# A change to a kernel

A Trainium2 kernel in raw Bass. Each change is traced through the code before it is run; then its result is given, and at the end why.

## The inputs

From the reference program:

~~~python
D_MODEL = 1024
BATCH = 1
SEQ = 1024
DEPTH = 1
DEC_BATCH = 1
DEC_SEQ = 32
PAST_LEN = 512
CHUNK = 64
N_META = 16
Q_BLOCK = 128
META_PAD = Q_BLOCK - N_META
RET_HEADS = 4
RET_QK_DIM = D_MODEL // 8
RET_V_DIM = D_MODEL // 4
RET_QK_W = RET_HEADS * RET_QK_DIM
RET_V_W = RET_HEADS * RET_V_DIM
FOX_HEADS = 8
FOX_DIM = D_MODEL // 8
FOX_W = FOX_HEADS * FOX_DIM
D_FF = 4 * D_MODEL
ROPE_BASE = 10000.0
EPS = 1e-6
NEG_INF = -1e30
IN_SIZES = (RET_QK_W, RET_QK_W, RET_V_W, RET_V_W, FOX_W, FOX_W, FOX_W, FOX_HEADS, D_MODEL, D_MODEL)
IN_W = 2 * RET_QK_W + 2 * RET_V_W + 3 * FOX_W + FOX_HEADS + 2 * D_MODEL
kernel_name = "hybrid_retention_fox_stream_step"
_drawn_inputs = setup_inputs
def setup_inputs(seed: int = 0) -> dict:
    key = jax.random.key(seed)
    ks = jax.random.split(key, 20)
    nrm = jax.random.normal
    x_prompt = nrm(ks[0], (BATCH, SEQ, D_MODEL), jnp.float32)
    x_sample = nrm(ks[1], (DEC_BATCH, DEC_SEQ, D_MODEL), jnp.float32)
    state_ret = 0.3 * nrm(ks[2], (DEPTH, DEC_BATCH, RET_HEADS, RET_QK_DIM, RET_V_DIM), jnp.float32)
    cache_fox_k = nrm(ks[3], (DEPTH, DEC_BATCH, PAST_LEN, FOX_HEADS, FOX_DIM), jnp.float32)
    cache_fox_v = nrm(ks[4], (DEPTH, DEC_BATCH, PAST_LEN, FOX_HEADS, FOX_DIM), jnp.float32)
    b_forget = jnp.linspace(1.0, 5.0, FOX_HEADS, dtype=jnp.float32)[None, :] + 0.1 * nrm(ks[5], (DEPTH, FOX_HEADS), jnp.float32)
    cache_fox_logf = jax.nn.log_sigmoid(
        b_forget[:, None, None, :] + 0.5 * nrm(ks[6], (DEPTH, DEC_BATCH, PAST_LEN, FOX_HEADS), jnp.float32))
    meta_tokens = nrm(ks[7], (N_META, D_MODEL), jnp.float32)
    norm1_g = 1.0 + 0.02 * nrm(ks[8], (DEPTH, D_MODEL), jnp.float32)
    w_in = nrm(ks[9], (DEPTH, D_MODEL, IN_W), jnp.float32) * D_MODEL ** -0.5
    q_norm_g = 1.0 + 0.02 * nrm(ks[10], (DEPTH, FOX_DIM), jnp.float32)
    k_norm_g = 1.0 + 0.02 * nrm(ks[11], (DEPTH, FOX_DIM), jnp.float32)
    ret_gn_g = 1.0 + 0.02 * nrm(ks[12], (DEPTH, RET_V_W), jnp.float32)
    w_ret_out = nrm(ks[13], (DEPTH, RET_V_W, D_MODEL), jnp.float32) * RET_V_W ** -0.5
    w_fox_out = nrm(ks[14], (DEPTH, FOX_W, D_MODEL), jnp.float32) * FOX_W ** -0.5
    w_o = nrm(ks[15], (DEPTH, D_MODEL, D_MODEL), jnp.float32) * D_MODEL ** -0.5
    norm2_g = 1.0 + 0.02 * nrm(ks[16], (DEPTH, D_MODEL), jnp.float32)
    w_ff1 = nrm(ks[17], (DEPTH, D_MODEL, D_FF), jnp.float32) * D_MODEL ** -0.5
    w_ff2 = nrm(ks[18], (DEPTH, D_FF, D_MODEL), jnp.float32) * D_FF ** -0.5
    return {"x_prompt": x_prompt, "x_sample": x_sample, "state_ret": state_ret,
            "cache_fox_k": cache_fox_k, "cache_fox_v": cache_fox_v, "cache_fox_logf": cache_fox_logf,
            "meta_tokens": meta_tokens, "norm1_g": norm1_g, "w_in": w_in, "b_forget": b_forget,
            "q_norm_g": q_norm_g, "k_norm_g": k_norm_g, "ret_gn_g": ret_gn_g,
            "w_ret_out": w_ret_out, "w_fox_out": w_fox_out, "w_o": w_o, "norm2_g": norm2_g,
            "w_ff1": w_ff1, "w_ff2": w_ff2}
def setup_inputs(seed=0):
    import zlib
    import numpy as np
    out = dict(_drawn_inputs(seed))
    spreads = {}
    factors = {'q_norm_g': 186.898, 'ret_gn_g': 22.17, 'norm2_g': 9.279}
    for name, (base, spread) in spreads.items():
        noise = np.random.default_rng([zlib.crc32(name.encode()), seed]).standard_normal(out[name].shape)
        drawn = base * np.exp(spread * noise) if base else spread * noise
        out[name] = __import__('jax').numpy.asarray(drawn.astype(out[name].dtype))
    for name, factor in factors.items():
        out[name] = (out[name] * factor).astype(out[name].dtype)
    return out
~~~

## The kernel

This version passes the check below. Parts that the changes do not touch are left out, as marked.

~~~python
from contextlib import ExitStack
import concourse.bass as bass
from concourse import mybir
F32 = mybir.dt.float32
F32R = mybir.dt.float32r
ALU = mybir.AluOpType
ACT = mybir.ActivationFunctionType
AX = mybir.AxisListType
P = 128
D = 1024
KC = D // P
SEQ = 1024
NT = SEQ // P
NS = 32
NM = 16
NPAST = 512
NC = NPAST // P
TOUT = SEQ + NS
TALL = TOUT + NM
TPAD = (NT + 1) * P
NQ = NT + 1
FH = 8
RH = 4
RV = 256
EPS = 1e-6
# ... lines 26 to 29 left out
NB = 2
MB = 6
def hybrid_step(nc, x_prompt, x_sample, state_ret, cache_k, cache_v, cache_logf, meta, norm1_g, w_in,
# ... lines 33 to 36 left out
    def sb(name, shape, dt=F32, stack=ctx):
        return stack.enter_context(nc.sbuf_tensor(name, shape, dt))
    def sem(name):
        return ctx.enter_context(nc.semaphore(name))
    def wait(eng, s, value):
        if not isinstance(value, int) or value > 0:
            eng.wait_ge(s, value)
    xp = x_prompt.rearrange("a t d -> (a t) d")
    xs = x_sample.rearrange("a t d -> (a t) d")
# ... lines 46 to 52 left out
    wout = w_o.rearrange("l (k p) n -> p (l k) n", p=P)
    wf1 = w_ff1.rearrange("l (k p) n -> p (l k) n", p=P)
    wf2 = w_ff2.rearrange("l (k p) n -> p (l k) n", p=P)
    yp = y_prompt.rearrange("a t d -> (a t) d")
    ys = y_sample.rearrange("a t d -> (a t) d")
# ... lines 58 to 65 left out
    def dram(name, shape, dt=F32):
        return nc.dram_tensor(name, shape, dt, kind="Internal").ap()
    pq = dram("q_rows", (NM + SEQ, D))
    sq = dram("q_rows_sample", (NS, D))
    prv = dram("rv_rows", (NM + SEQ, D))
    srv = dram("rv_rows_sample", (NS, D))
    rot = dram("rotated", (8, P, TALL))
    gates = dram("gates", (3 * KC, P, TOUT))
# ... lines 74 to 80 stand in the diff
    wh = sb("w_hi", [P, 4, UNIT], F32R)
    wl = sb("w_lo", [P, 4, UNIT], F32R)
    ident = sb("ident", [P, P])
# ... lines 84 to 89 stand in the diff
    bfT = sb("b_forget_col", [FH, 1])
    def arena(sizes):
        with ExitStack() as s:
            return [sb(n, shape, dt, s) for n, shape, dt in sizes]
    xt, xn, g1, xsq = arena([("x_rows", [P, NQ, D], F32), ("xn_rows", [P, 2, D], F32), ("norm1_bc", [P, D], F32), ("x_squares", [P, 2, D], F32)])
    lfc, cosT, sinT, gq, gk, cst, crow, lfr, ncum, _, junk, lf, _, rows = arena([
# ... lines 96 to 100 left out
    (stage, _, _, prob, qT, pT, kcT, rtmp, kT, qrow, mix, krow, kcrow, ncr, vrow, vmrow, vsrow, vcrow,
     fst, _, ncm) = arena([
# ... lines 103 to 109 left out
        ("fox_stage", [P, TOUT], F32), ("ret_loads", [P, 3848], F32), ("negc_masked", [P, TOUT], F32)])
    (_, mT, state, sTd, kd, qg, rvrow, rvm, rvs, yraw, bns, rgT, _, s0s, rqT, rkT, dec) = arena([
        ("stage_kept", [P, 2, TALL], F32), ("merged_T", [P, KC, TOUT], F32), ("ret_state", [P, RV], F32),
        ("scores_T", [P, 2, P], F32), ("k_decayed", [P, 2, P], F32), ("q_decayed", [P, 2, P], F32),
        ("rv_rows_sb", [P, NT, RV], F32), ("rv_rows_m", [NM, RV], F32), ("rv_rows_s", [NS, RV], F32),
# ... lines 115 to 129 stand in the diff
        ps = narrow.enter_context(nc.psum_tensor("ps_scores", [P, 3 * 512], F32))
        po = narrow.enter_context(nc.psum_tensor("ps_out", [P, 512], F32))
    pm = ctx.enter_context(nc.psum_tensor("ps_mlp", [P, MB, 512], F32))
    w_in_s = [sem(f"w_landed{i}") for i in range(2)]
    w_hi_s = sem("w_hi_ready")
    w_lo_s = sem("w_lo_ready")
    mm_done = sem("dense_done")
    bank_free = sem("dense_read")
# ... lines 138 to 141 left out
    a_ssq = sem("ssq_ready")
    a_root = sem("root_ready")
    v_norm = sem("rows_normed")
    t_done = [sem("turned0"), sem("turned1")]
    t_read = [sem("turn_read0"), sem("turn_read1")]
    a_hi = sem("act_hi_ready")
    a_lo = sem("act_lo_ready")
    T3 = [(0, 358), (358, 358), (716, 356)]
    O3 = [(0, 352), (352, 352), (704, 352)]
    class At:
        def __init__(self, first, step=0, i=None):
# ... lines 153 to 157 left out
        def mod(self, m):
            assert self.i is None or self.step % m == 0
            return self.first % m
        def times(self, m, plus=0):
            return At(self.first * m + plus, self.step * m, self.i).v
# ... lines 163 to 167 left out
    U_STRIP, N_STRIP = 1, 3
    U_TURN, N_TURN = U_STRIP + 2 * STRIPS, N_STRIP + NQ * STRIPS
    U_GB, N_GB = U_TURN + 3 * FH, N_TURN + 9 * FH
# ... lines 171 to 189 stand in the diff
        wait(sp, w_lo_s, (u - 1).v)
        k = src.shape[1]
        sp.dma_start(raw[:, u.mod(2), :].rearrange("p (k m) -> p k m", k=k), src).then_inc(w_in_s[u.mod(2)], 16)
    def split_hi(act, u, n):
        act.wait_ge(w_in_s[u.mod(2)], At(u.first // 2, u.step // 2, u.i).times(16, 16))
        wait(act, mm_done, n.v)
        nc.scalar.copy(wh[:, ring(u), :], raw[:, u.mod(2), :]).then_inc(w_hi_s, 1)
    def split_lo(dve, u):
        dve.wait_ge(w_hi_s, (u + 1).v)
        nc.vector.tensor_tensor(wl[:, ring(u), :], raw[:, u.mod(2), :], wh[:, ring(u), :],
# ... lines 200 to 206 stand in the diff
        for x in range(part * each, (part + 1) * each):
            k = x // 3
            lhs, rhs = ((b, hi), (a, lo), (a, hi))[x % 3]
            mm = nc.tensor.matmul(bank(n)[:, 0:w], lhs[:, k, m0:m0 + P], rhs[:, k, c:c + w],
                                  start=(x == 0), stop=(x == 3 * kc - 1))
        if part == parts - 1:
            mm.then_inc(mm_done, 1)
    def turned_step(pe, n, us, c, w, **kw):
        turned_piece(pe, n, us, c, w, 0, parts=1, **kw)
    def strip_step(pe, n, u, i):
        wait(pe, bank_free, (n - 1).v)
        for k in range(KC):
            us = (u + k // 4).mod(4)
            a, b = (x[:, us, 256 * (k % 4):256 * (k % 4) + 256] for x in (wh, wl))
            t = slice(i * P, i * P + P)
            for q, (lhs, rhs) in enumerate(((xh, b), (xl, a), (xh, a))):
                mm = nc.tensor.matmul(pd[:, n.mod(NB), 0:256], lhs[:, k, t], rhs,
                                      start=(k == 0 and q == 0), stop=(k == KC - 1 and q == 2))
        mm.then_inc(mm_done, 1)
    def link(dve, ins, chain):
        ins.then_inc(dch, 1)
        chain[0] = chain[0] + 1
        dve.wait_ge(dch, chain[0].v)
    def root_end(dve, w, scale, chain, c0=0):
        v, r, rr, e, t, o = (stat[:, x, c0:c0 + w] for x in (1, 2, 3, 4, 6, 5))
        link(dve, nc.vector.reciprocal(rr, r), chain)
        link(dve, nc.vector.tensor_tensor(e, rr, rr, ALU.mult), chain)
        link(dve, nc.vector.tensor_tensor(t, e, v, ALU.mult), chain)
        link(dve, nc.vector.tensor_scalar(e, t, -0.5, 1.5, ALU.mult, ALU.add), chain)
        link(dve, nc.vector.scalar_tensor_tensor(o, rr, scale, e, ALU.mult, ALU.mult), chain)
    def turn_rows_pe(pe, rows_ap, i, a_base, norm_base):
        pe.wait_ge(v_norm, norm_base + i + 1)
        for g in range(2):
            wait(pe, a_lo, a_base + max(2 * i + g - 1, 0))
            for c in range(4):
                mm = nc.tensor.transpose(pt[:, g, c * P:c * P + P],
                                         rows_ap[:, i % 2, (4 * g + c) * P:(4 * g + c + 1) * P], ident[:])
            mm.then_inc(t_done[g], 1)
# ... lines 245 to 248 left out
    def resplit_lo(dve, j, src, base):
        c, w = O3[j]
        for k in range(KC):
            dve.wait_ge(a_hi, base + KC * j + k + 1)
            nc.vector.tensor_tensor(xl[:, k, c:c + w], src[k][:, c:c + w], xh[:, k, c:c + w], ALU.subtract).then_inc(a_lo, 1)
        if j == 2:
            dve.wait_ge(a_lo, base + 3 * KC)
    def third_of(i):
        return min(2, (P * (i + 1) - 1) // O3[0][1])
    def third_last(j):
        return (O3[j][0] + O3[j][1] - 1) // P
    LAST_TURNS = [[[], [], []], [[0], [1], []], [[2], [3], [4]]]
    m_rows = [mT[:, k, :] for k in range(KC)]
# ... lines 262 to 264 left out
    def turn_rows_act(act, i, t_base):
        for g in range(2):
            act.wait_ge(t_done[g], t_base[g] + i + 1)
            nc.scalar.copy(act_cols(xh, i, g), pt[:, g, :].rearrange("p (c t) -> p c t", c=4)).then_inc(a_hi, 1)
    def turn_rows_dve(dve, i, h_base):
        for g in range(2):
            dve.wait_ge(a_hi, h_base + 2 * i + g + 1)
            nc.vector.tensor_tensor(act_cols(xl, i, g), pt[:, g, :].rearrange("p (c t) -> p c t", c=4),
                                    act_cols(xh, i, g), ALU.subtract).then_inc(a_lo, 1)
# ... lines 274 to 280 left out
                out.append((j, blocks[b:b + 4], len(out) % 2))
        out.append((NT, list(range(NC + 1)), len(out) % 2))
        return out
# ... lines 284 to 291 stand in the diff
        return [g for g in range(len(GROUPS)) if GROUPS[g][0] == j]
    NKEY = SEQ + NM
# ... lines 294 to 309 left out
    S_ROWS = slice(P - NS, P)
    def att_shape(j):
        return (slice(0, P), NM + P * (j + 1)) if j < NT else (S_ROWS, NPAST + NS)
    def read_group(eng_copy, g):
        j, blocks, bank = GROUPS[g]
# ... lines 315 to 357 left out
    r_v = sem("ret_var_ready")
# ... lines 359 to 362 left out
    r_sto = sem("ret_stored")
    f_in = sem("fox_landed"); ar_in = sem("ret_out_back")
    g_in = [sem("gate_landed0"), sem("gate_landed1")]
# ... lines 366 to 378 stand in the diff
    def _(sp):
        sp.dma_start(ident[:], c_ident).then_inc(const_in, 16)
        def load_xrows(i):
            sp.dma_start(xt[:, i, :], xp[i * P:(i + 1) * P, :]).then_inc(x_in[i], 16)
        for i in range(3):
            load_xrows(i)
        sp.dma_start(g1[:], norm1_g[0].partition_broadcast(P)).then_inc(const_in, 16)
# ... lines 386 to 403 left out
        for dst, src in ((crow[:], clf.rearrange("(c p) h -> p c h", p=P)), (gq[:], q_norm_g[0].partition_broadcast(P)),
                         (gk[:], k_norm_g[0].partition_broadcast(P)), (cosT[:], c_cos), (sinT[:], c_sin)):
# ... lines 406 to 453 left out
        def load_gate(x, kind):
            sp.wait_ge(bank_free, N_FOX + 3 * (x - 1))
            sp.dma_start(stage[:, x % 2, 0:TOUT], gates[3 * (x % 8) + kind]).then_inc(g_in[x % 2], 16)
# ... lines 457 to 459 left out
        def load_ret_v(r):
            c = slice(r * RV, r * RV + RV)
            for dst, src in ((rvrow[:], prv[NM:, c].rearrange("(i p) d -> p i d", p=P)), (rvm[:], prv[0:NM, c]),
                             (rvs[:], srv[:, c])):
                sp.dma_start(dst, src).then_inc(ld_rv, 16)
        def load_ret_gate(r):
            for dst, src in ((s0s[:], st_in[r]), (rgT[:, 0, :], gates[6 * r]), (rgT[:, 1, :], gates[6 * r + 3])):
                sp.dma_start(dst, src).then_inc(ld_s, 16)
        for x in range(2):
            branch_unit(x)
# ... lines 470 to 475 stand in the diff
        branch_unit(3)
        sp.wait_ge(stored, ST_GB)
        load_ret_gate(0)
        for r in range(RH):
# ... lines 480 to 506 left out
            if fox or r == 1:
                load_gate(x - 4, 2 if r < 3 else 1)
            if r + 1 < RH:
# ... lines 510 to 556 stand in the diff
        sp.wait_ge(stored, ST_RET)
        sp.wait_ge(r_sto, RH * 64)
# ... lines 559 to 564 stand in the diff
            else:
                pool.wait_ge(bank_free, (n + NQ).v)
            src = rows[:, s.mod(2)]
# ... lines 568 to 608 left out
        def ret_head(r, gb):
# ... lines 610 to 623 left out
            for e in range(2):
                pool.dma_start(row_of(retT, r, 2, e), rgT[:, e, :]).then_inc(r_sto, 16)
            pool.wait_ge(r_sto, r.times(64, 64))
            if gb:
                store_gb(3)
# ... lines 629 to 644 stand in the diff
        for i in range(4):
            turn_rows_pe(pe, xn, i, 0, 0)
        pe.wait_ge(w_lo_s, 2)
# ... lines 648 to 659 left out
        def logf_turns():
            pe.wait_ge(small_in, 80)
            for c in range(NC):
                mm = nc.tensor.transpose(pt[0:FH, 0, c * P:c * P + P], crow[:, c, :], ident[:])
            mm.then_inc(t_done[0], 1)
            pe.wait_ge(lf_ok, 1)
            for i in range(NQ):
                w = P if i < NT else NS + NM
                mm = nc.tensor.transpose(pt[0:w, 1, FH * i:FH * i + FH], lf[:, i * P:i * P + w], ident[0:FH, 0:FH])
# ... lines 669 to 677 left out
        def tgroup(h, g):
            j, blocks, bank = GROUPS[g]
# ... lines 680 to 783 left out
        def ret_head(r, fox):
# ... lines 785 to 799 left out
            for q, (e, tiles) in enumerate(RT_GROUPS):
                if q >= 2:
                    pe.wait_ge(r_tr, r.times(5, q - 1))
                for x, (ee, i, w) in enumerate(tiles):
                    mm = nc.tensor.transpose(pt[:, q % 2, P * x:P * x + w], yraw[0:w, i, ee * P:ee * P + P], ident[0:w, 0:w])
                mm.then_inc(r_t, 1)
                ret_piece(r, fox, 27 + q)
            for p in range(32, 36):
                ret_piece(r, fox, p)
# ... lines 809 to 828 stand in the diff
                pe.wait_ge(w_lo_s, g.times(8, U_MLP + q + 1))
            turned_step(pe, At(N_MLP + G_N * g.first + 3 * q + j, G_N * g.step, g.i), (U_MLP + q) % 4, c, w)
        def ff2(g, q, m, j, step):
# ... lines 832 to 839 stand in the diff
                pe.wait_ge(w_lo_s, g.times(8, U_MLP + 5 + q))
# ... lines 841 to 864 stand in the diff
                ff1(At(7), q, j)
        for j in range(3):
            pe.wait_ge(u_lo, 7 * 12 + 10 + j)
            for q in range(4):
                pe.wait_ge(w_lo_s, U_END - 3 + q)
# ... lines 870 to 877 left out
    def _(act):
# ... lines 879 to 969 left out
        def open_gate(x, i=None, step=0):
            act.wait_ge(g_in[x % 2], At(16 * (x // 2 + 1), 8 * step, i).v)
            nc.scalar.activation(stage[:, x % 2, 0:TOUT], stage[:, x % 2, 0:TOUT], ACT.Sigmoid).then_inc(g_ok, 1)
# ... lines 973 to 993 left out
        for j in range(3):
            act.wait_ge(mm_done, N_FOX - 2 + j)
            resplit_hi(j, m_rows)
        with act.Fori(0, 2) as i:
            ret_head(At(2, 1, i), True)
        act.wait_ge(ar_in, 16 * 6)
        act.wait_ge(r_tr, 5 * RH)
# ... lines 1001 to 1050 stand in the diff
        dve.wait_ge(const_in, 48)
        def norm1_batch(b):
            dve.wait_ge(a_ssq, 3 * b + 3)
            c = slice(3 * b, 3 * b + 3)
            nc.vector.tensor_scalar(stat[:, 1, c], stat[:, 0, c], 1.0 / D, EPS, ALU.mult, ALU.add).then_inc(ms_ok, 1)
            dve.wait_ge(a_root, b + 1)
            root_end(dve, 3, 1.0, ch, 3 * b)
        def norm_row(i, src, dst, gain, t_base):
            if i >= 2:
                for g in range(2):
                    dve.wait_ge(t_done[g], t_base[g] + i - 1)
            nc.vector.scalar_tensor_tensor(dst[:, i % 2, :], src[:, i, :], stat[:, 5, i:i + 1], gain[:],
                                           ALU.mult, ALU.mult).then_inc(v_norm, 1)
# ... lines 1064 to 1109 left out
        def strip(s, gain=None, scale=None):
            u, n = At(U_STRIP + 2 * s.first, 2 * s.step, s.i), At(N_STRIP + NQ * s.first, NQ * s.step, s.i)
            for i in range(NQ):
# ... lines 1113 to 1125 left out
                if 1 <= i <= 3:
                    for x in range(3 * i - 3, 3 * i):
                        for e in range(2):
                            r = rows[:, 1 - s.mod(2), x, e * P:e * P + P]
                            ins = nc.vector.scalar_tensor_tensor(r, r, stat[:, 5, 2 * x + e:2 * x + e + 1], gain[:], ALU.mult, ALU.mult)
# ... lines 1131 to 1148 left out
        ch[0] = At(c0.first + 20)
# ... lines 1150 to 1234 left out
        ch[0] = At(c0.first + 10 * FH)
# ... lines 1236 to 1269 left out
        def ret_head(r, fox):
# ... lines 1271 to 1314 left out
            for q, (e, tiles) in enumerate(RT_GROUPS):
                dve.wait_ge(r_t, r.times(5, q + 1))
                gain = lambda ee: gnT[:, bass.ds(r.times(2, ee), 1)]
                if e is not None:
                    t0 = tiles[0][1] * P
                    ins = nc.vector.scalar_tensor_tensor(rgT[:, e, t0:t0 + 512], pt[:, q % 2, :], gain(e),
                                                         rgT[:, e, t0:t0 + 512], ALU.mult, ALU.mult)
                else:
                    for ee in range(2):
                        ins = nc.vector.scalar_tensor_tensor(rgT[:, ee, SEQ:TOUT], pt[:, q % 2, P * ee:P * ee + NS],
# ... lines 1325 to 1342 left out
        resplit_lo(dve, 2, ret_rows, A_FOX)
        dve.wait_ge(r_sto, 64 * RH)
        for q in range(KC):
            split_lo(dve, At(U_RET + q + 2))
            for j, (c, w) in enumerate(O3):
# ... lines 1348 to 1437 stand in the diff
            y_out(i)
    ctx.close()
_INS = ["x_prompt", "x_sample", "state_ret", "cache_fox_k", "cache_fox_v", "cache_fox_logf", "meta_tokens",
        "norm1_g", "w_in", "b_forget", "q_norm_g", "k_norm_g", "ret_gn_g", "w_ret_out", "w_fox_out", "w_o",
        "norm2_g", "w_ff1", "w_ff2"]
_OUTS = [(1, 1024, 1024), (1, 32, 1024), (1, 1, 4, 128, 256), (1, 1, 1040, 8, 128), (1, 1, 1040, 8, 128),
         (1, 1, 1040, 8), (1, 1, 4, 128, 256), (1, 1, 32, 8, 128), (1, 1, 32, 8, 128), (1, 1, 32, 8)]
def shape_constants():
    import numpy as np
    f = np.float32
    ident = np.eye(P, dtype=f)
# ... lines 1449 to 1486 left out
~~~

## The check

Each version is built for the chip and then run in the instruction-level simulator with its race detector on. The run must end, and the outputs must be finite and agree with the reference within bounds. A version can fail by a data race, a semaphore race, a deadlock, NaN or inf, wrong values, a read of memory that it has not written, or a refusal by the build. The simulator fills memory that was never written with NaN and refuses most reads of bytes that still belong to an earlier tile. The race detector takes semaphore waits and drains, with what follows from them, as order. Queue order serves between TensorE's matmuls and transposes, except in the row-tile case below; on another engine it does not order a compute instruction's write after an earlier compute instruction's read, whatever the distance. It also counts as data races, when nothing orders them, two engines on one PSUM bank and 32-partition quadrant, reads included; two matmuls from different row tiles of one tiling mode into one bank and quadrant; and two Pool instructions in which different Q7 cores both read or both write the same 16 partitions, the cores being counted from each operand's start partition. A wait on an engine's compute instruction covers its earlier compute instructions. Most reads of SBUF or PSUM bytes last written under another tensor's name are refused, padding included.

## Change 1, to the kernel above

~~~diff
--- before.py
+++ after.py
@@ -74,7 +74,6 @@
     negc = dram("neg_cumsum", (FH, SEQ + NM + NPAST + NS))
     foxT = dram("fox_out_T", (KC, P, TOUT))
     retT = dram("ret_out_T", (KC, P, TOUT))
-    hrow = dram("h_rows", (TOUT, D))
     xh = sb("act_hi", [P, KC, TPAD], F32R)
     xl = sb("act_lo", [P, KC, TPAD], F32R)
     raw = sb("w_raw", [P, 2, UNIT])
@@ -84,6 +83,8 @@
     maskf = sb("mask", [P, P])
     stat = sb("stat", [P, 8, 18])
     gnT = sb("gn_gain", [P, KC])
+    g2T = sb("norm2_gain", [P, KC])
+    ones = sb("ones", [P, P])
     mx = sb("neg_max", [P, 2])
     lsum = sb("row_sum", [P, 2])
     linv = sb("row_sum_inv", [P, 2])
@@ -115,15 +116,19 @@
         ("y_raw", [P, NQ, RV], F32), ("bn_stats", [P, NQ, 8], F32), ("ret_gate_T", [P, 2, TOUT], F32),
         ("attention_end", [P, 312], F32), ("sample_state", [P, RV], F32), ("rqT", [P, TALL], F32),
         ("rkT", [P, TALL], F32), ("decay", [P, 264], F32)])
-    _, _, _, araw0, _, mtmp, _, araw1 = arena([
+    _, _, _, araw0, _, araw1 = arena([
         ("stage_kept2", [P, 2, TALL], F32), ("merged_T_kept", [P, KC, TOUT], F32), ("ret_state_kept", [P, RV], F32),
-        ("ret_out_back0", [P, 3, TOUT], F32), ("x_again_kept", [P, 3008], F32), ("gated", [P, 2, 352], F32),
-        ("kept", [P, 1504], F32), ("ret_out_back1", [P, 3, TOUT], F32)])
-    hsb, hn, xrow, g2, hsq = arena([("h_sb", [P, NQ, D], F32), ("hn_rows", [P, 2, D], F32),
-                               ("x_again", [P, 2, NQ, 256], F32), ("norm2_bc", [P, D], F32), ("h_squares", [P, 2, D], F32)])
-    yT, hback, yout, uh, ul, relu, usq = arena([
-        ("y_T", [P, KC, TOUT], F32), ("h_back", [P, 2, D], F32), ("y_rows", [P, 2, D], F32),
-        ("u_hi", [P, 4, TOUT], F32R), ("u_lo", [P, 4, TOUT], F32R), ("relu", [P, 2, 352], F32), ("u", [P, 2, 352], F32)])
+        ("ret_out_back0", [P, 3, TOUT], F32), ("x_again_kept", [P, 5216], F32), ("ret_out_back1", [P, 3, TOUT], F32)])
+    _, _, yT, xrow, ssq, mtmp = arena([
+        ("stage_kept3", [P, 2, TALL], F32), ("merged_T_kept2", [P, KC, TOUT], F32), ("y_T", [P, KC, TOUT], F32),
+        ("x_again", [P, 6 * 352], F32), ("h_square_sums", [P, TOUT], F32), ("gated", [P, 2, 352], F32)])
+    xrow = xrow[:, 0:2 * D].rearrange("p (b d) -> p b d", b=2)
+    _, rt, _, hsq = arena([("to_roots", [P, 19040], F32), ("roots", [P, 6, 352], F32), ("sums_kept", [P, TOUT], F32),
+                           ("h_squares", [P, 2, 352], F32)])
+    _, yout = arena([("to_y_rows", [P, 19040], F32), ("y_rows", [P, 2, D], F32)])
+    uh, ul, relu, usq, hnt = arena([
+        ("u_hi", [P, 4, TOUT], F32R), ("u_lo", [P, 4, TOUT], F32R), ("relu", [P, 2, 352], F32), ("u", [P, 2, 352], F32),
+        ("hn_T", [P, 2, 352], F32)])
     pt = ctx.enter_context(nc.psum_tensor("ps_turn", [P, 2, 512], F32))
     with ExitStack() as narrow:
         pd = narrow.enter_context(nc.psum_tensor("ps_dense", [P, NB, 512], F32))
@@ -171,19 +176,19 @@
     U_FOX, N_FOX = U_GB + 8, N_GB + 24
     U_RET, N_RET = U_FOX + 8, N_FOX + 24
     U_WO, N_WO = U_RET + 8, N_RET + 24
-    U_MLP, N_MLP = U_WO + 8, N_WO + 4 * NQ
+    U_MLP, N_MLP = U_WO + 8, N_WO + 24
     G_N = 36
     U_END = U_MLP + 64
     A_NORM1 = 2 * NQ
-    A_FOX, A_RET, A_M, A_NORM2 = A_NORM1 + 24, A_NORM1 + 48, A_NORM1 + 72, A_NORM1 + 72 + 2 * NQ
+    A_FOX, A_RET, A_M, A_NORM2 = A_NORM1 + 24, A_NORM1 + 48, A_NORM1 + 72, A_NORM1 + 96
     ST_STRIP = 48
     ST_TURN = ST_STRIP * STRIPS
     ST_GB = ST_TURN + 64 * FH
     ST_RET = ST_GB + 16 * 8
-    def in_mlp(n):
-        return n.first >= N_MLP
+    def wide(n):
+        return n.first >= N_WO
     def bank(n):
-        return pm[:, (n - N_MLP).mod(MB)] if in_mlp(n) else pd[:, n.mod(NB)]
+        return pm[:, (n - N_WO + NB).mod(MB)] if wide(n) else pd[:, n.mod(NB)]
     def ring(u):
         return 1 + (u.first - U_TURN) % 3 if U_TURN <= u.first < U_GB else u.mod(4)
     def load_unit(sp, u, src):
@@ -200,7 +205,7 @@
                                 ALU.subtract).then_inc(w_lo_s, 1)
     def turned_piece(pe, n, us, c, w, part, hi=xh, lo=xl, kc=KC, m0=0, parts=3):
         if part == 0:
-            wait(pe, bank_free, (n - ((MB if in_mlp(n) else NB) - 1)).v)
+            wait(pe, bank_free, (n - ((MB if wide(n) else NB) - 1)).v)
         width = UNIT // kc
         a, b = (x[:, us, :].rearrange("p (k m) -> p k m", m=width) for x in (wh, wl))
         each = 3 * kc // parts
@@ -284,8 +289,12 @@
     GROUPS = att_groups()
     PER_BANK = [sum(g[2] == b for g in GROUPS) for b in range(2)]
     T_ATT = [NQ + 1, NQ + 1]
-    T_NORM2 = [T_ATT[b] + FH * PER_BANK[b] for b in range(2)]
-    T_FIN = [T_NORM2[b] + NQ for b in range(2)]
+    T_X = [T_ATT[b] + FH * PER_BANK[b] for b in range(2)]
+    T_FIN = [T_X[b] + NQ for b in range(2)]
+    X_SLOTS = [(2, 0), (2, 2), (3, 1), (4, 0), (4, 2), (5, 1), (6, 0), (6, 2), (7, 1)]
+    WO_STEPS = [(q, j) for q in range(4) for j in range(3)] + [(q, j) for j in range(3) for q in range(4, KC)]
+    UP_STEPS = [(q, j) for q in range(4) for j in range(3)]
+    UP_FIRST = [(q, j) for j in range(3) for q in range(4)]
     def nth(g):
         return sum(x[2] == GROUPS[g][2] for x in GROUPS[:g])
     def step_groups(j):
@@ -366,13 +375,14 @@
     g_ok = sem("gate_open")
     m_ok = sem("merged_ready")
     x2_in = [sem("x_again0"), sem("x_again1")]; g2_in = sem("norm2_landed")
-    hz_ok = sem("h_pad_zero")
-    h_st = sem("h_stored"); hb_in = [sem("h_back0"), sem("h_back1")]
+    ones_ok = sem("ones_set")
+    x_rd = sem("x_turn_read")
+    n2_sq = sem("h_square_ready"); n2_add = sem("h_square_added"); n2_sum = sem("h_sum_done")
+    n2_v = sem("h_mean_square"); n2_r = sem("h_root"); n2_h = sem("h_normed")
     u_relu = sem("relu_ready")
     u_hi = sem("u_hi_ready")
     u_lo = sem("u_lo_ready")
-    y_zero = sem("y_T_zero")
-    y_rd = sem("y_turn_read")
+    y_rd = sem("y_turn_read0"); y_ra = sem("y_turn_read1")
     y_st = [sem("y_stored0"), sem("y_stored1")]
     block = ctx.enter_context(nc.Block())
     @block.sync
@@ -470,6 +480,7 @@
         sp.wait_ge(stored, ST_TURN + 64 * 7)
         load_ret_qk(0)
         sp.dma_start(gnT[:], ret_gn_g.rearrange("a (k p) -> p (a k)", p=P), allow_slow_non_contiguous=True).then_inc(ld_g, 16)
+        sp.dma_start(g2T[:], norm2_g.rearrange("a (k p) -> p (a k)", p=P), allow_slow_non_contiguous=True).then_inc(g2_in, 16)
         branch_unit(2)
         sp.wait_ge(s_done, 9 * (FH - 1) + 1)
         load_ret_v(0)
@@ -510,47 +521,42 @@
                 sp.wait_ge(r_sto, 64 * (r + 1))
                 load_ret_gate(r + 1)
         load_gate(9, 1)
-        def load_x(s):
-            c = slice(256 * s, 256 * s + 256)
-            sp.dma_start(xrow[:, s % 2, 0:NT, :], xp[:, c].rearrange("(i p) d -> p i d", p=P)).then_inc(x2_in[s % 2], 16)
-            sp.dma_start(xrow[0:NS, s % 2, NT, :], xs[:, c]).then_inc(x2_in[s % 2], 16)
-        def wo_units(s):
-            for j in range(2):
-                load_unit(sp, At(U_WO + 2 * s + j), wout[:, 4 * j:4 * j + 4, 256 * s:256 * s + 256])
+        def load_x(i):
+            if i >= 2:
+                sp.wait_ge(t_done[1], T_X[1] + i - 1)
+            if i < NT:
+                sp.dma_start(xrow[:, i % 2, :], xp[i * P:i * P + P, :]).then_inc(x2_in[i % 2], 16)
+            else:
+                sp.dma_start(xrow[0:NS, i % 2, :], xs).then_inc(x2_in[i % 2], 16)
+        def wo_unit(q):
+            load_unit(sp, At(U_WO + q), wout[:, :, q * P:q * P + P])
         for q in range(5):
             branch_unit(19 + q)
             load_gate(10 + q, 1)
             if q == 1:
                 sp.wait_ge(a_lo, A_RET)
-                sp.dma_start(g2[:], norm2_g[0].partition_broadcast(P)).then_inc(g2_in, 16)
+                sp.wait_ge(r_sto, 64 * RH)
                 load_x(0)
-                load_x(1)
+            if q:
+                load_x(q)
+        load_x(5)
+        load_x(6)
+        wo_unit(0)
+        load_x(7)
         load_gate(15, 1)
-        for s in range(3):
-            wo_units(s)
-        sp.wait_ge(bank_free, N_WO + NQ)
-        load_x(2)
-        wo_units(3)
-        sp.wait_ge(bank_free, N_WO + 2 * NQ)
-        load_x(3)
+        load_x(8)
+        for q in range(1, KC):
+            wo_unit(q)
         with sp.Fori(0, 8) as g:
             for q in range(4):
                 load_unit(sp, At(U_MLP + q, 8, g), wf1[:, :, bass.ds(g * 512 + q * P, P)])
             for q in range(4):
                 load_unit(sp, At(U_MLP + 4 + q, 8, g), wf2[:, bass.ds(g * 4, 4), 256 * q:256 * q + 256])
-        sp.wait_ge(h_st, 128)
-        sp.wait_ge(a_lo, A_NORM2)
-        def hload(i):
-            n = P if i < NT else NS
-            sp.dma_start(hback[0:n, i % 2, :], hrow[i * P:i * P + n, :]).then_inc(hb_in[i % 2], 16)
-        hload(0)
-        hload(1)
         for i in range(NQ):
-            sp.wait_ge(y_rd, 2 * i + 2)
-            n = P if i < NT else NS
-            sp.dma_start(yp[i * P:i * P + P, :] if i < NT else ys, yout[0:n, i % 2, :]).then_inc(y_st[i % 2], 16)
-            if i + 2 < NQ:
-                hload(i + 2)
+            sp.wait_ge(y_rd, i + 1)
+            sp.wait_ge(y_ra, i + 1)
+            r = slice(0, P) if i < NT else S_ROWS
+            sp.dma_start(yp[i * P:i * P + P, :] if i < NT else ys, yout[r, i % 2, :]).then_inc(y_st[i % 2], 16)
         sp.wait_ge(y_st[0], 16 * 5)
         sp.wait_ge(y_st[1], 16 * 4)
         sp.wait_ge(lf_st, 64)
@@ -559,6 +565,7 @@
     @block.gpsimd
     def _(pool):
         nc.gpsimd.memset(xt[:, NT, :], 0.0).then_inc(pad_ok, 1)
+        nc.gpsimd.memset(ones[:], 1.0).then_inc(ones_ok, 1)
         def store_strip(s, prompt, sample, c, normed, n=None):
             if normed:
                 pool.wait_ge(strip_ok, (s + 1).v)
@@ -629,16 +636,6 @@
         for half in range(2):
             with pool.Fori(0, 2) as i:
                 ret_head(At(2 * half, 1, i), half == 0)
-        pool.wait_ge(a_lo, A_M)
-        nc.gpsimd.memset(hsb[:, NT, :], 0.0).then_inc(hz_ok, 1)
-        for s in range(4):
-            c = slice(256 * s, 256 * s + 256)
-            pool.wait_ge(bank_free, N_WO + NQ * (s + 1))
-            pool.dma_start(hrow[0:SEQ, c].rearrange("(i p) d -> p i d", p=P), hsb[:, 0:NT, c]).then_inc(h_st, 16)
-            pool.dma_start(hrow[SEQ:, c], hsb[0:NS, NT, c]).then_inc(h_st, 16)
-            pool.wait_ge(h_st, 32 * (s + 1))
-        pool.wait_ge(v_norm, 2 * NQ)
-        nc.gpsimd.memset(yT[:], 0.0).then_inc(y_zero, 1)
     @block.tensor
     def _(pe):
         pe.wait_ge(const_in, 48)
@@ -809,20 +806,42 @@
             pe.wait_ge(r_tr, r.times(5, 5))
         for r in range(RH):
             ret_head(At(r), r >= 2)
+        def turn_x(i):
+            pe.wait_ge(x2_in[i % 2], 16 * (i // 2 + 1))
+            for g in range(2):
+                if i:
+                    pe.wait_ge(x_rd, 2 * i + g - 1)
+                for c in range(4):
+                    mm = nc.tensor.transpose(pt[:, g, c * P:c * P + P], xrow[:, i % 2, (4 * g + c) * P:(4 * g + c + 1) * P], ident[:])
+                mm.then_inc(t_done[g], 1)
+        def sum_third(j):
+            c, w = O3[j]
+            pe.wait_ge(n2_add, 4 * j + 13)
+            if j == 0:
+                pe.wait_ge(x_rd, 2 * NQ)
+                pe.wait_ge(ones_ok, 1)
+            if j == 2:
+                pe.wait_ge(n2_v, 1)
+            nc.tensor.matmul(pt[:, j % 2, 0:w], ones[:], ssq[:, c:c + w], start=True, stop=True).then_inc(n2_sum, 1)
         for q in range(KC):
             pe.wait_ge(w_lo_s, U_RET + q + 1)
             for j, (c, w) in enumerate(O3):
+                if (q, j) in X_SLOTS:
+                    turn_x(X_SLOTS.index((q, j)))
                 if q == 0:
                     pe.wait_ge(a_lo, A_FOX + KC * (j + 1))
                 turned_step(pe, At(N_RET + 3 * q + j), (U_RET + q) % 4, c, w)
-        for s in range(4):
-            u, n = At(U_WO + 2 * s), At(N_WO + NQ * s)
-            pe.wait_ge(w_lo_s, (u + 2).v)
-            for i in range(NQ):
-                pe.wait_ge(a_lo, A_RET + KC * (third_of(i) + 1))
-                strip_step(pe, n + i, u, i)
-                if s == 3 and i >= 4:
-                    turn_rows_pe(pe, hn, i - 4, A_M, NQ)
+        for i, (q, j) in enumerate(WO_STEPS):
+            c, w = O3[j]
+            if j == 0:
+                pe.wait_ge(w_lo_s, U_WO + q + 1)
+            if q == 0:
+                pe.wait_ge(a_lo, A_RET + KC * (j + 1))
+            if i == MB - NB:
+                pe.wait_ge(bank_free, N_WO)
+            turned_step(pe, At(N_WO + i), (U_WO + q) % 4, c, w)
+            if i in (16, 20):
+                sum_third((i - 16) // 4)
         def ff1(g, q, j):
             c, w = O3[j]
             if j == 0:
@@ -832,8 +851,8 @@
             c, w = O3[j]
             turned_step(pe, At(N_MLP + G_N * g.first + 12 + step, G_N * g.step, g.i), (U_MLP + q) % 4, c, w,
                         hi=uh, lo=ul, kc=4, m0=m * P)
-        def group(g, first_unit=True):
-            for q in range(0 if first_unit else 1, 4):
+        def group(g, up_from=0):
+            for q in range(up_from, 4):
                 for j in range(3):
                     ff1(g, q, j)
             for q in range(4):
@@ -841,24 +860,30 @@
                 for m in range(2):
                     for j in range(3):
                         if q == 0 and m == 0:
-                            pe.wait_ge(u_lo, g.times(12, 10 + j))
+                            pe.wait_ge(u_lo, g.times(12, 4 * j + 4 if up_from else 10 + j))
                         ff2(g, q, m, j, 6 * q + 3 * m + j)
-        for j in range(3):
-            for i in ((5,), (6, 7), (8,))[j]:
-                turn_rows_pe(pe, hn, i, A_M, NQ)
-            pe.wait_ge(a_lo, A_M + 2 * (third_last(j) + 1))
-            ff1(At(0), 0, j)
-        group(At(0), False)
+        for i, (q, j) in enumerate(UP_FIRST):
+            c, w = O3[j]
+            if j == 0:
+                pe.wait_ge(w_lo_s, U_MLP + q + 1)
+            if q == 0:
+                pe.wait_ge(a_lo, A_M + KC * (j + 1))
+            for part in range(3):
+                turned_piece(pe, At(N_MLP + i), (U_MLP + q) % 4, c, w, part)
+                if i == 0 and part == 1:
+                    sum_third(2)
+        group(At(0), 4)
         for g in range(1, 7):
             group(At(g))
         def turn_y(i):
-            w = P if i < NT else NS
+            t = slice(i * P, i * P + P) if i < NT else slice(TOUT - P, TOUT)
             pe.wait_ge(bank_free, N_MLP + 7 * G_N + 12 + 8 * (third_of(i) + 1))
+            if i == 0:
+                pe.wait_ge(n2_v, 3)
             for g in range(2):
-                if i:
-                    pe.wait_ge(y_rd, 2 * i + g - 1)
+                wait(pe, (y_rd, y_ra)[g], i)
                 for c in range(4):
-                    mm = nc.tensor.transpose(pt[0:w, g, c * P:c * P + P], yT[:, 4 * g + c, i * P:i * P + w], ident[:])
+                    mm = nc.tensor.transpose(pt[:, g, c * P:c * P + P], yT[:, 4 * g + c, t], ident[:])
                 mm.then_inc(t_done[g], 1)
         for q in range(4):
             for j in range(3):
@@ -1001,50 +1026,92 @@
         for j in range(3):
             act.wait_ge(mm_done, N_RET - 2 + j)
             resplit_hi(j, ret_rows)
-        with act.Fori(0, 2) as i:
-            for q in range(4):
-                open_gate(8 + q, i, 4)
-                split_hi(act, At(U_RET + q + 2, 4, i), At(N_RET + 3 * q, 12, i))
+        def x_read(i):
+            w = P if i < NT else NS
+            for g in range(2):
+                act.wait_ge(t_done[g], T_X[g] + i + 1)
+                nc.scalar.copy(yT[:, 4 * g:4 * g + 4, i * P:i * P + w], pt[:, g, :].rearrange("p (c t) -> p c t", c=4)[:, :, 0:w]).then_inc(x_rd, 1)
+        for q in range(KC):
+            open_gate(8 + q)
+            split_hi(act, At(U_RET + q + 2), At(N_RET + 3 * q))
+            if q == 2:
+                act.wait_ge(a_lo, A_RET)
+                act.wait_ge(r_sto, 64 * RH)
+            for i in range(NQ):
+                if X_SLOTS[i][0] == q:
+                    x_read(i)
         for j in range(3):
             act.wait_ge(mm_done, N_WO - 2 + j)
             act.wait_ge(m_ok, 3 * KC - 2 + j)
             resplit_hi(j, m_rows)
-        for s in range(4):
-            for j in range(2):
-                split_hi(act, At(U_WO + 2 * s + 2 + j), At(N_WO + NQ * s))
-        def root3(b):
-            act.wait_ge(r_v, RH + 1 + b)
-            nc.scalar.activation(stat[:, 2, 3 * b:3 * b + 3], stat[:, 1, 3 * b:3 * b + 3], ACT.Sqrt).then_inc(a_root, 1)
-        for i in range(NQ):
-            act.wait_ge(bank_free, N_WO + 3 * NQ + i + 1)
-            wait(act, a_ssq, NQ + i - 1)
-            nc.scalar.activation(hsq[:, i % 2, :], hsb[:, i, :], ACT.Square, accum_out=stat[:, 0, i:i + 1]).then_inc(a_ssq, 1)
-            if i in (3, 6):
-                root3(i // 3 - 1)
-            if i >= 4:
-                turn_rows_act(act, i - 4, T_NORM2)
-        root3(2)
-        for i in range(5, NQ):
-            turn_rows_act(act, i, T_NORM2)
+        def h_square(i):
+            q, j = WO_STEPS[i]
+            c, w = O3[j]
+            act.wait_ge(bank_free, N_WO + i + 1)
+            if i >= 5:
+                act.wait_ge(n2_add, i - 4)
+            dst = hsq[:, i % 2, 0:w] if q else ssq[:, c:c + w]
+            nc.scalar.activation(dst, yT[:, q, c:c + w], ACT.Square).then_inc(n2_sq, 1)
+        def h_root(j):
+            w = O3[j][1]
+            act.wait_ge(n2_v, j + 1)
+            nc.scalar.activation(rt[:, 1, 0:w], rt[:, 0, 0:w], ACT.Sqrt).then_inc(n2_r, 1)
+        def h_hi(j, ks):
+            c, w = O3[j]
+            for k in ks:
+                act.wait_ge(n2_h, KC * j + k + 1)
+                nc.scalar.copy(xh[:, k, c:c + w], hnt[:, k % 2, 0:w]).then_inc(a_hi, 1)
+        split_hi(act, At(U_WO + 2), At(N_WO - 3))
+        split_hi(act, At(U_WO + 3), At(N_WO))
+        for i in range(24):
+            if i in (3, 6, 9, 12):
+                split_hi(act, At(U_WO + i // 3 + 3), At(N_WO + i))
+            if i in (21, 22):
+                split_hi(act, At(U_MLP + i - 21), At(N_WO + i))
+            h_square(i)
+            if i in (16, 20):
+                h_root(i // 4 - 4)
+            if i in (17, 21):
+                h_hi(i // 4 - 4, range(4))
+            if i in (18, 22):
+                h_hi(i // 4 - 4, range(4, KC))
+        def up(n, q, c, w, s):
+            act.wait_ge(mm_done, (n + 1).v)
+            nc.scalar.activation(relu[:, s % 2, 0:w], bank(n)[:, 0:w], ACT.Relu).then_inc(u_relu, 1)
+            act.wait_ge(bank_free, (n + 1).v)
+            nc.scalar.copy(uh[:, q, c:c + w], usq[:, s % 2, 0:w]).then_inc(u_hi, 1)
         def mlp_group(g, tail):
-            for q in range(4):
-                split_hi(act, At(U_MLP + q + 2, 8, g), At(N_MLP + 3 * q, G_N, g))
-                for j, (c, w) in enumerate(O3):
-                    n = At(N_MLP + 3 * q + j, G_N, g)
-                    act.wait_ge(mm_done, (n + 1).v)
-                    par = (3 * q + j) % 2
-                    nc.scalar.activation(relu[:, par, 0:w], bank(n)[:, 0:w], ACT.Relu).then_inc(u_relu, 1)
-                    act.wait_ge(bank_free, (n + 1).v)
-                    nc.scalar.copy(uh[:, q, c:c + w], usq[:, par, 0:w]).then_inc(u_hi, 1)
+            for s, (q, j) in enumerate(UP_STEPS):
+                if j == 0:
+                    split_hi(act, At(U_MLP + q + 2, 8, g), At(N_MLP + 3 * q, G_N, g))
+                up(At(N_MLP + s, G_N, g), q, *O3[j], s)
             if tail:
                 for q in range(2):
                     split_hi(act, At(U_END - 2 + q), At(N_MLP + 7 * G_N + 9 + 3 * q))
                 return
             for q in range(4):
                 split_hi(act, At(U_MLP + 6 + q, 8, g), At(N_MLP + 12 + 6 * q, G_N, g))
-        with act.Fori(0, 7) as g:
+        for s, (q, j) in enumerate(UP_FIRST):
+            if s < 2:
+                split_hi(act, At(U_MLP + s + 2), At(N_MLP + s - 1))
+            up(At(N_MLP + s), q, *O3[j], s)
+            if s == 1:
+                h_root(2)
+            if s in (2, 3):
+                h_hi(2, range(4 * s - 8, 4 * s - 4))
+            if s in (9, 10):
+                split_hi(act, At(U_MLP + s - 5), At(N_MLP + s))
+        for q in range(4):
+            split_hi(act, At(U_MLP + 6 + q), At(N_MLP + 12 + 6 * q))
+        with act.Fori(1, 7) as g:
             mlp_group(g, False)
         mlp_group(7, True)
+        for i in range(NQ):
+            r = slice(0, P) if i < NT else S_ROWS
+            if i >= 2:
+                act.wait_ge(y_st[i % 2], 16 * (i // 2))
+            act.wait_ge(t_done[1], T_FIN[1] + i + 1)
+            nc.scalar.copy(yout[r, i % 2, 512:1024], pt[r, 1, :]).then_inc(y_ra, 1)
     @block.vector
     def _(dve):
         ch = [At(0)]
@@ -1348,90 +1415,118 @@
                 gated(At(N_RET + 3 * q + j), 9 + q, q % 2, mT[:, q, c:c + w], c, w, False)
                 if q == KC - 1 and j < 2:
                     resplit_lo(dve, j, m_rows, A_RET)
-        def norm2_batch(b):
-            dve.wait_ge(a_ssq, NQ + 3 * b + 3)
-            c = slice(3 * b, 3 * b + 3)
-            nc.vector.tensor_scalar(stat[:, 1, c], stat[:, 0, c], 1.0 / D, EPS, ALU.mult, ALU.add).then_inc(r_v, 1)
-            dve.wait_ge(a_root, 12 + RH + b)
-            root_end(dve, 3, 1.0, ch, 3 * b)
-        def norm2_row(i):
-            norm_row(i, hsb, hn, g2, T_NORM2)
-        def norm2_split(i):
-            turn_rows_dve(dve, i, A_M)
-        for s in range(4):
-            dve.wait_ge(x2_in[s % 2], 32 * (s // 2 + 1))
-            if s == 3:
-                dve.wait_ge(g2_in, 16)
-            for i in range(NQ):
-                n = At(N_WO + NQ * s + i)
-                if s == 0 and i == 0:
-                    dve.wait_ge(bank_free, N_WO)
-                if s == 0 and i == 2:
-                    resplit_lo(dve, 2, m_rows, A_RET)
-                if s == 0 and i == NT:
-                    dve.wait_ge(hz_ok, 1)
-                dve.wait_ge(mm_done, (n + 1).v)
-                m = P if i < NT else NS
-                nc.vector.tensor_tensor(hsb[0:m, i, 256 * s:256 * s + 256], pd[0:m, n.mod(NB), 0:256],
-                                        xrow[0:m, s % 2, i, :], ALU.add).then_inc(bank_free, 1)
-                if i in ((1, 2) if s == 3 else (4, 5)):
-                    split_lo(dve, At(U_WO + 2 * s + (2 if i in (1, 4) else 3)))
-                if s == 3 and i >= 3:
-                    if i in (3, 6):
-                        norm2_batch(i // 3 - 1)
-                    norm2_row(i - 3)
-                    if i >= 4:
-                        norm2_split(i - 4)
-        norm2_batch(2)
-        for i in range(6, NQ):
-            norm2_row(i)
-            norm2_split(i - 1)
-        norm2_split(NQ - 1)
-        def mlp_group(g, tail):
+        def h_read(i):
+            q, j = WO_STEPS[i]
+            c, w = O3[j]
+            n = At(N_WO + i)
+            dve.wait_ge(mm_done, (n + 1).v)
+            y = yT[:, q, c:c + w]
+            nc.vector.tensor_tensor(y, y, bank(n)[:, 0:w], ALU.add).then_inc(bank_free, 1)
+        def h_sum(i):
+            q, j = WO_STEPS[i]
+            c, w = O3[j]
+            if q == 0:
+                return
+            dve.wait_ge(n2_sq, i + 1)
+            wait(dve, n2_add, i - 3)
+            nc.vector.tensor_tensor(ssq[:, c:c + w], ssq[:, c:c + w], hsq[:, i % 2, 0:w], ALU.add).then_inc(n2_add, 1)
+        def h_scale(j):
+            w = O3[j][1]
+            dve.wait_ge(n2_sum, j + 1)
+            nc.vector.tensor_scalar(rt[:, 0, 0:w], pt[:, j % 2, 0:w], 1.0 / D, EPS, ALU.mult, ALU.add).then_inc(n2_v, 1)
+            dve.wait_ge(n2_r, j + 1)
+            v, r, rr, e, t, o = (rt[:, x, 0:w] for x in range(6))
+            link(dve, nc.vector.reciprocal(rr, r), ch)
+            link(dve, nc.vector.tensor_tensor(e, rr, rr, ALU.mult), ch)
+            link(dve, nc.vector.tensor_tensor(t, e, v, ALU.mult), ch)
+            link(dve, nc.vector.tensor_scalar(e, t, -0.5, 1.5, ALU.mult, ALU.add), ch)
+            link(dve, nc.vector.tensor_tensor(o, rr, e, ALU.mult), ch)
+        def h_lo(j, k):
+            c, w = O3[j]
+            dve.wait_ge(a_hi, A_M + KC * j + k + 1)
+            nc.vector.tensor_tensor(xl[:, k, c:c + w], hnt[:, k % 2, 0:w], xh[:, k, c:c + w], ALU.subtract).then_inc(a_lo, 1)
+        def h_norm(j, ks):
+            c, w = O3[j]
+            dve.wait_ge(g2_in, 16)
+            for k in ks:
+                nc.vector.scalar_tensor_tensor(hnt[:, k % 2, 0:w], yT[:, k, c:c + w], g2T[:, k:k + 1], rt[:, 5, 0:w],
+                                               ALU.mult, ALU.mult).then_inc(n2_h, 1)
+                if k:
+                    h_lo(j, k - 1)
+            if k == KC - 1:
+                h_lo(j, k)
+        resplit_lo(dve, 2, m_rows, A_RET)
+        split_lo(dve, At(U_WO + 2))
+        dve.wait_ge(x_rd, 2 * NQ)
+        for i in range(24):
+            h_read(i)
+            if i:
+                h_sum(i - 1)
+            if i in (15, 19, 23):
+                h_sum(i)
+            if i in (0, 3, 6, 9, 12):
+                split_lo(dve, At(U_WO + i // 3 + 3))
+            if i in (21, 22):
+                split_lo(dve, At(U_MLP + i - 21))
+            if i in (16, 20):
+                h_scale(i // 4 - 4)
+            if i in (17, 21):
+                h_norm(i // 4 - 4, range(4))
+            if i in (18, 22):
+                h_norm(i // 4 - 4, range(4, KC))
+        def up(n, q, c, w, s, count):
+            dve.wait_ge(u_relu, count)
+            nc.vector.scalar_tensor_tensor(usq[:, s % 2, 0:w], bank(n)[:, 0:w], 0.0, relu[:, s % 2, 0:w],
+                                           ALU.max, ALU.mult).then_inc(bank_free, 1)
+            dve.wait_ge(u_hi, count)
+            nc.vector.tensor_tensor(ul[:, q, c:c + w], usq[:, s % 2, 0:w], uh[:, q, c:c + w], ALU.subtract).then_inc(u_lo, 1)
+        def accumulate(n, q, m, j):
+            c, w = O3[j]
+            dve.wait_ge(mm_done, (n + 1).v)
+            dve.wait_ge(bank_free, n.v)
+            y = yT[:, 2 * q + m, c:c + w]
+            nc.vector.tensor_tensor(y, y, bank(n)[:, 0:w], ALU.add).then_inc(bank_free, 1)
+        def down(g, static=False):
             for q in range(4):
-                split_lo(dve, At(U_MLP + q + 2, 8, g))
-                for j, (c, w) in enumerate(O3):
-                    n = At(N_MLP + 3 * q + j, G_N, g)
-                    par = (3 * q + j) % 2
-                    dve.wait_ge(u_relu, At(3 * q + j + 1, 12, g).v)
-                    nc.vector.scalar_tensor_tensor(usq[:, par, 0:w], bank(n)[:, 0:w], 0.0, relu[:, par, 0:w],
-                                                   ALU.max, ALU.mult).then_inc(bank_free, 1)
-                    dve.wait_ge(u_hi, At(3 * q + j + 1, 12, g).v)
-                    nc.vector.tensor_tensor(ul[:, q, c:c + w], usq[:, par, 0:w], uh[:, q, c:c + w], ALU.subtract).then_inc(u_lo, 1)
-            def accumulate(q, m, j, step):
-                c, w = O3[j]
-                n = At(N_MLP + 12 + step, G_N, g) if not tail else At(N_MLP + 7 * G_N + 12 + step)
-                dve.wait_ge(mm_done, (n + 1).v)
-                dve.wait_ge(bank_free, n.v)
-                y = yT[:, 2 * q + m, c:c + w]
-                nc.vector.tensor_tensor(y, y, bank(n)[:, 0:w], ALU.add).then_inc(bank_free, 1)
-            if tail:
-                for q in range(2):
-                    split_lo(dve, At(U_END - 2 + q))
-                for j in range(3):
-                    for q in range(4):
-                        for m in range(2):
-                            accumulate(q, m, j, 8 * j + 2 * q + m)
-                        if q:
-                            for i in LAST_TURNS[j][q - 1]:
-                                y_out(i)
-                return
-            dve.wait_ge(y_zero, 1)
-            for q in range(4):
-                split_lo(dve, At(U_MLP + 6 + q, 8, g))
+                split_lo(dve, At(U_MLP + 6 + q, 0 if static else 8, g))
                 for m in range(2):
                     for j in range(3):
-                        accumulate(q, m, j, 6 * q + 3 * m + j)
+                        accumulate(At(N_MLP + 12 + 6 * q + 3 * m + j, 0 if static else G_N, g), q, m, j)
+        def mlp_group(g, tail):
+            for s, (q, j) in enumerate(UP_STEPS):
+                if j == 0:
+                    split_lo(dve, At(U_MLP + q + 2, 8, g))
+                up(At(N_MLP + s, G_N, g), q, *O3[j], s, At(s + 1, 12, g).v)
+            if not tail:
+                down(g)
+                return
+            for q in range(2):
+                split_lo(dve, At(U_END - 2 + q))
+            for j in range(3):
+                for q in range(4):
+                    for m in range(2):
+                        accumulate(At(N_MLP + 7 * G_N + 12 + 8 * j + 2 * q + m), q, m, j)
+                    if q:
+                        for i in LAST_TURNS[j][q - 1]:
+                            y_out(i)
         def y_out(i):
-            w = P if i < NT else NS
-            dve.wait_ge(hb_in[i % 2], 16 * (i // 2 + 1))
+            r = slice(0, P) if i < NT else S_ROWS
             if i >= 2:
                 dve.wait_ge(y_st[i % 2], 16 * (i // 2))
-            for g in range(2):
-                dve.wait_ge(t_done[g], T_FIN[g] + i + 1)
-                nc.vector.tensor_tensor(yout[0:w, i % 2, 512 * g:512 * g + 512], pt[0:w, g, :],
-                                        hback[0:w, i % 2, 512 * g:512 * g + 512], ALU.add).then_inc(y_rd, 1)
-        with dve.Fori(0, 7) as g:
+            dve.wait_ge(t_done[0], T_FIN[0] + i + 1)
+            nc.vector.tensor_copy(yout[r, i % 2, 0:512], pt[r, 0, :]).then_inc(y_rd, 1)
+        for s, (q, j) in enumerate(UP_FIRST):
+            if s < 2:
+                split_lo(dve, At(U_MLP + s + 2))
+            up(At(N_MLP + s), q, *O3[j], s, s + 1)
+            if s == 1:
+                h_scale(2)
+            if s in (2, 3):
+                h_norm(2, range(4 * s - 8, 4 * s - 4))
+            if s in (9, 10):
+                split_lo(dve, At(U_MLP + s - 5))
+        down(None, True)
+        with dve.Fori(1, 7) as g:
             mlp_group(g, False)
         mlp_group(7, True)
         for i in range(5, NQ):
~~~

### Trace

**Step 1. The hunks, in order.**
- DRAM `hrow` is removed; SBUF `g2T`, `ones` added.
- Arenas: `mtmp` moves; new `yT`, `xrow`, `ssq`, `rt`, `hsq`, `yout`, `hnt`.
- `N_MLP` becomes `N_WO + 24`, `A_NORM2` becomes `A_NORM1 + 96`; `bank` uses the six banks of `pm` from `N_WO` on.
- New step lists `X_SLOTS`, `WO_STEPS`, `UP_STEPS`, `UP_FIRST`; new semaphores `x_rd`, `n2_*`, `ones_ok`, `y_ra`.
- SP: loads of x rows by token tile, `wo_unit`, outputs from `yout`. Pool: the `hrow` stores and the `yT` memset are removed, the `ones` memset added.
- PE: `turn_x`, `sum_third`, transposed output-projection steps, first MLP group in `UP_FIRST` order.
- ACT: `x_read`, `h_square`, `h_root`, `h_hi`, half of the output copies.
- DVE: `h_read`, `h_sum`, `h_scale`, `h_norm`, `down`, half of the output copies.

**Step 2. Arena addresses, in fp32 columns.** `yT` is 10592..19040, `xrow` 19040..21152, `ssq` 21152..22208, `mtmp` and later `hsq` 22208..22912. `araw1` stays at 14016 + 5216 = 19232..22400, so `xrow`, `ssq` and `mtmp` overlap it. Is `mtmp` written too early? DVE writes it after `resplit_lo(dve, 2, ret_rows, A_FOX)`, which waits for all its `a_lo` increments and earlier for `a_hi`, so both readers are finished. `xrow` loads wait for `a_lo` at `A_RET` and `r_sto` at 64 * RH. `x_read` has the same two waits before it writes `yT` over `rgT` and `araw0`.

The printed sum, taking UNIT as 1024 because 4 columns of 256 fill it: 91648 for the arena, 73728 for `xh`/`xl`, 32768 for `wh`/`wl`, 8192 for `raw`, 512 * 3 for `ident`, `maskf`, `ones`, 576 for `stat`, 64 for gains, some 28 for scalars. That is 208540 bytes against about 212,800. Hidden arenas fitted before.

**Step 3. PSUM banks.** `(n - N_WO + NB).mod(MB)` gives banks 2, 3, 4, 5, 0, 1 for the first six output-projection steps. Banks 0 and 1 are `pd`'s, and `if i == MB - NB` waits for `bank_free` at `N_WO`. From i = 6 the wait is n - 5, which frees the bank of n - 6. 24 and 36 are both multiples of 6, so the rotation continues through the MLP.

**Step 4. Turning x.** `turn_x(i)` for half g waits `x_rd` at 2i + g - 1, which is exactly the count after `x_read(i - 1)` of that half. i = 0 follows `r_tr`. Tile 8 loads 32 rows only, into slot 0, whose other rows still hold tile 6 under the same name; `[:, :, 0:w]` drops those columns. SP reuses a slot after `t_done[1]` at `T_X[1] + i - 1`, the turn of tile i - 2. DVE's `dve.wait_ge(x_rd, 2 * NQ)` stands before `h_read(0)`.

**Step 5. Weight ring.** `split_hi(U_WO + 2)` waits `N_WO - 3`, the end of U_RET + 6. At i = 3, 6, 9, 12 units U_WO + 4..7 wait for the three steps of the unit they replace. U_MLP at i = 21 replaces U_WO + 4, last used at i = 20. In `UP_FIRST`, unit U_MLP ends at s = 8 and is replaced at s = 9. DVE's `split_lo` calls name the same units in the same order, so no unit is skipped.

**Step 6. Squares: the run by hand.** `WO_STEPS` has i = 0..11 with q = 0..3, then i = 12..15 = (4..7, 0), i = 16..19 for j = 1, i = 20..23 for j = 2. `h_sum` returns only for q = 0, so each call with i >= 3 adds and increments `n2_add`.
- i = 3: `h_read(3)`, `h_sum(2)`, which returns.
- i = 4: `h_sum(3)`, `n2_add` = 1.
- i = 14: `h_sum(13)`, `n2_add` = 11.
- i = 15: `h_sum(14)` gives 12, then `if i in (15, 19, 23)` calls `h_sum(15)`, giving 13.
- i = 16: `if i: h_sum(i - 1)` calls `h_sum(15)` a second time, giving 14.

Does any line suppress that second call? Neither the `if i:` nor the body of `h_sum` excludes 16; its two waits, `n2_sq` at 16 and `n2_add` at 12, are already met. So (7, 0)'s squares are added twice, and the same happens with 19 at i = 20.

**Step 7. What orders the second add.** It writes `ssq[:, 0:352]`. PE's `sum_third(0)` reads those columns after step i = 16 under `pe.wait_ge(n2_add, 4 * j + 13)`, that is 13, reached by the first `h_sum(15)`. Its other waits are `x_rd` 18 and `ones_ok`. The matmul before it waits `bank_free` at N_WO + 11. None covers the fourteenth increment.

In the other direction, DVE reaches the second add after `h_read(16)`, which waits `mm_done` at N_WO + 17; `sum_third(0)` comes after that matmul and increments only `n2_sum`, first awaited in `h_scale(0)`, later than the add. A PE read and a DVE write of the same bytes are therefore unordered.

The second add also reads what the first `h_sum(15)` wrote, with a wait for 12 only. The Trainium skill's VectorE page says that the DRAIN after each op does not make such a same-engine read-after-write safe; there is an intervening `h_read(16)`, but by the check's rule it does not order the pair.

**Step 8. Third 1.** With one surplus, `n2_add` is 14 after i = 16, 15 to 17 after `h_sum(16)` to `h_sum(18)`. `sum_third(1)` waits for 17, reached before `h_sum(19)` is counted, so PE may read before either add of (7, 1). ACT's reuse of `hsq` is still safe: `h_square(17)` waits for `bank_free` N_WO + 18, whose `h_read(17)` follows the second add on DVE.

**Step 9. Remaining places.** Does surplus cause a hang? Every `n2_add` wait is met early, never late, so no. `h_norm`/`h_lo` alternate `hnt` slots with `h_lo(k - 1)` gated by `a_hi` before slot reuse. `turn_y(0)` waits `n2_v` at 3. The last y tile takes rows 96..127 from `TOUT - P`, matching `S_ROWS`. Removed Pool waits guarded only the removed stores and memset.

**Step 10. Weighing.** The race on `ssq` is met first: the missing order holds whatever the timing. Wrong sums of squares (the last block counted twice in thirds 0 and 1) would follow, but the detector is expected to stop at the race. The forecast is a data race.

Verdict before the run: it fails with a data race (chance of passing: 3 in 100).

### Result

The version deadlocked.

~~~text
DeadlockException: Deadlock detected!
simulate(): machine quiescent with 11 timeline(s) still parked — deadlock:
  Core 0: DVE waits for PE, PE waits for SP, SP waits for DVE.
  The program has branches, so an instruction said to be still to come may never run.
  Core 0: DVE is stuck at I-19870 (TensorTensor, kernel.py:1334): dense_done (Sem104) is 281 and must be >= 282. PE I-10462 (Matmult, kernel.py:215) would add 1, but comes 32 instructions after I-10428, where PE is stuck; 321 more instructions would add to it.
  Core 0: PE is stuck at I-10428 (EventSemaphore, just before kernel.py:815): x_again0 (Sem172) is 32 and must be >= 48. SP I-526 (DMACopy, kernel.py:528) would add 16, but comes 1 instruction after I-524, where SP is stuck; 2 more instructions would add to it.
  Core 0: SP is stuck at I-524 (DMACopy, kernel.py:466): dense_read (Sem105) is 281 and must be >= 282. DVE I-19870 (TensorTensor, kernel.py:1334) would add 1, but DVE is stuck at it; 141 more instruct
~~~

## Trying a fix

PE stands in `turn_x(4)`, where x_again0 is 32 and must reach 48. SP would load tile 4 with `load_x(4)`, but that line follows `load_gate(14, 1)`, whose `dense_read` wait is 282 = N_RET + 15 (N_RET likely 267, STRIPS likely 16). That counts step (4, 2), while `X_SLOTS` puts turn 4 before that step: DVE lacks its 282nd `dense_done`. The message is cut in SP's line. The change's loop order set this off; the load must precede the gate. Tiles 2 to 4 move; tiles 0 and 1 keep their place, since gate 11 also orders their first write. Two hidden faults are mended: step 6's repeated `h_sum(15)`, with `h_sum(19)`, and `hnt`, rewritten by DVE with no wait after `h_lo(j, k - 2)` reads its slot, against step 9.

~~~diff
--- before.py
+++ after.py
@@ -533,4 +533,6 @@
         for q in range(5):
             branch_unit(19 + q)
+            if q > 1:
+                load_x(q)
             load_gate(10 + q, 1)
             if q == 1:
@@ -538,6 +540,5 @@
                 sp.wait_ge(r_sto, 64 * RH)
                 load_x(0)
-            if q:
-                load_x(q)
+                load_x(1)
         load_x(5)
         load_x(6)
@@ -1450,4 +1451,5 @@
             dve.wait_ge(g2_in, 16)
             for k in ks:
+                dve.wait_ge(a_lo, A_M + KC * j + k - 1)
                 nc.vector.scalar_tensor_tensor(hnt[:, k % 2, 0:w], yT[:, k, c:c + w], g2T[:, k:k + 1], rt[:, 5, 0:w],
                                                ALU.mult, ALU.mult).then_inc(n2_h, 1)
@@ -1461,5 +1463,5 @@
         for i in range(24):
             h_read(i)
-            if i:
+            if i and i not in (16, 20):
                 h_sum(i - 1)
             if i in (15, 19, 23):
~~~

`load_x(4)` now waits only for turn 2, before step (3, 1), so the circle opens; tiles 5 to 8 load ahead of their slots. The adds count 13, 17 and 21 as `sum_third` expects. The `a_lo` wait before each `hnt` write names an earlier DVE increment, so it cannot block. No buffer is added. The remaining risk is a further race in the later code, which no run has reached yet, or one in left-out lines. Chance of passing: 72 in 100.

The patched version passed the check.

The pass confirms the load order; no run tested the `h_sum` or `hnt` hunk alone, and the patched version was not run on a chip. The patch cures the cycle and keeps the change. "must precede the gate": by the printed waits, turning tile 4 at (5, 0) would also do; that was not run. "waits only for turn 2": `load_x(4)` also stands behind `load_gate(13, 1)` and `branch_unit(23)`. The value of STRIPS is set in left-out lines, but the cycle does not rest on it: `N_FOX + 3 * (x - 1)` for gate 14 is N_RET + 15 whatever STRIPS is.

## Why change 1 failed

The deciding rule shows in the message, which places the load behind the instruction where SP is stuck: a wait blocks everything behind it in SP's stream. Before the change DVE first read x in the output-projection steps, after every step a gate load waits for. The cycle depends on no timing, so a chip would hang too; the Trainium skill's page on debugging hangs lists unsatisfiable waits as a cause (not run there).

The trace in hindsight. Step 4 checked the `x_rd` waits of `turn_x`, but the loads that feed it only for slot reuse: "SP reuses a slot after `t_done[1]`". It assumed that `load_x(i)` is reached in time and never set `load_gate`'s printed `sp.wait_ge(bank_free, N_FOX + 3 * (x - 1))` beside `X_SLOTS`. Tiles 0 to 3 clear it; tile 4 does not. Step 9 asked about a hang only for `n2_add`.

The race of steps 6 to 8 follows from the code, but lies beyond the deadlock, so no run showed it. Step 10's "The race on `ssq` is met first" is therefore false: the run stops before any output-projection step. Its "would follow" is too strong as well: nothing stops `sum_third(0)` from reading before the second add, and by step 8 `sum_third(1)` may read before either add of (7, 1). In the patched version `if i and i not in (16, 20):` removes the second `h_sum(15)` and `h_sum(19)`.

Step 9 also closed `hnt` wrongly. The `a_hi` wait in `h_lo` covers ACT's read, not DVE's own read in `h_lo(j, k - 2)` before DVE overwrites that slot; by the check's rule queue order does not order that pair. The patched version adds `dve.wait_ge(a_lo, A_M + KC * j + k - 1)`. No run showed this race either.

To carry over. When a change puts new loads behind existing waits on an issuing queue and new consumers between numbered steps, compute for each load the step count that it and its predecessors wait for. Check that the consumer does not stand before one of those steps.
